# A change to a kernel

A Trainium2 kernel in raw Bass. Each change is traced through the code before it is run; then its result is given, and at the end why.

## The inputs

From the reference program:

~~~python
D_MODEL = 1024
BATCH = 1
SEQ = 512
DEPTH = 1
N_META = 16
GRID_W = 64
NA_WIN_ROWS = 8
NA_WIN_COLS = 16
NA_HEADS = 8
NA_HEAD_DIM = 64
NA_WIDTH = NA_HEADS * NA_HEAD_DIM
GLA_HEADS = 4
GLA_DK = 64
GLA_DV = 128
GLA_KW = GLA_HEADS * GLA_DK
GLA_VW = GLA_HEADS * GLA_DV
GLA_GATE_RANK = 16
GLA_GATE_TAU = 16.0
GLA_CHUNK = 64
MIX_WIDTH = NA_WIDTH + GLA_VW
IN_COLS = 3 * NA_WIDTH + 2 * GLA_KW + 2 * GLA_VW + 2 * GLA_GATE_RANK
D_FF = 2816
CONV_W = 3
RMS_EPS = 1e-6
N_HEADS = 8
HEAD_DIM = 64
ATTN_WIDTH = N_HEADS * HEAD_DIM
IDX_HEADS = 8
IDX_DIM = 64
TOPK_MAX = 256
Q_BLOCK = 128
CONV_CH = 512
CONV_WIDTH = 31
D_FF_2 = -(-8 * D_MODEL // (3 * 256)) * 256
N_MOD = 6
EPS = 1e-6
_drawn_inputs = setup_inputs
def setup_inputs(seed=0):
    out = dict(first_inputs(seed))
    for name, value in second_inputs(seed + 1).items():
        if name != "x":
            out[name + "_2"] = value
    return out
def setup_inputs(seed=0):
    import zlib
    import numpy as np
    out = dict(_drawn_inputs(seed))
    spreads = {}
    factors = {'ffn_conv_b': 3.201,
     'norm_mix_g_2': 8.0,
     'b_dw_2': 23.913,
     'conv_ln_g_2': 37.753,
     'conv_ln_b_2': 39.032,
     'norm_ffn_g_2': 8.0,
     'b_ada_2': 4.335,
     'norm_final_g_2': 7.697}
    for name, (base, spread) in spreads.items():
        noise = np.random.default_rng([zlib.crc32(name.encode()), seed]).standard_normal(out[name].shape)
        drawn = base * np.exp(spread * noise) if base else spread * noise
        out[name] = __import__('jax').numpy.asarray(drawn.astype(out[name].dtype))
    for name, factor in factors.items():
        out[name] = (out[name] * factor).astype(out[name].dtype)
    return out
~~~

## The kernel

This version passes the check below. Parts that the changes do not touch are left out, as marked.

~~~python
import numpy as np
import concourse.bass as bass
from concourse import mybir
from contextlib import ExitStack
F32 = mybir.dt.float32
F32R = mybir.dt.float32r
I32 = mybir.dt.int32
ALU = mybir.AluOpType
ACT = mybir.ActivationFunctionType
AX = mybir.AxisListType
P = 128
D = 1024
# ... lines 13 to 45 left out
UNITS = [("z", 1), ("q_gl", 2), ("k_gl", 2), ("v_gl", 4), ("q_na", 4), ("k_na", 4), ("v_na", 4),
         ("g_gl", 4), ("w_o", 8), ("ffn_in", 2 * JF), ("ffn_out", 24),
         ("u2", 8), ("qi2", 4), ("ki2", 1), ("wi2", 1), ("q2", 4), ("k2", 4), ("v2", 4),
         ("ga2", 8), ("gb2", 8), ("proj2", 8), ("out2", 8), ("ffn_in2", 2 * JF), ("ffn_out2", 24)]
# ... lines 50 to 67 left out
def build(nc, wstream, ada, hT, vecs, consts, masks, scanm, bias, up, out):
    ctx = ExitStack()
    with ctx:
# ... lines 71 to 87 left out
        ones = sb("ones", [P, P], at); at += 512
# ... lines 89 to 93 left out
        def v(name, k=0, n=1):
            return vec[:, VCOL[name] + k:VCOL[name] + k + n]
        csilu = small[:, 0:8]
# ... lines 97 to 144 left out
        sc = sb("sc", [P, 3, 2, 400], arena(QGL))
        vT = sb("vT", [P, 4, T], arena(TX))
        pt = sb("pt", [P, 2, 2, 512], arena(QGL + 9600))
        otok = sb("otok", [P, 2, 512], arena(QGL + 17792))
        osq = sb("osq", [P, 512], arena(QGL + 21888))
        yhi = sb("yhi", [P, JF, SEQ], arena(0), F32R)
        ylo = sb("ylo", [P, JF, SEQ], arena(45056), F32R)
        FB = 90112
        av = sb("av", [P, 3, FT + 4], arena(FB))
        ag = sb("ag", [P, 3, FT + 4], arena(FB + 6240))
        tv = sb("tv", [P, 3, SEQ], arena(FB + 12480))
        tg = sb("tg", [P, 3, SEQ], arena(FB + 18624))
        yf = sb("yf", [P, 3, SEQ], arena(FB + 24768))
        m1 = sb("m1", [P, KD, FT], arena(0))
        sq2 = sb("sq2", [P, 2, T], arena(FB))
        ub2 = sb("ub2", [P, 2, T], arena(FB + 4224))
        rstd2 = sb("rstd2", [P, T], arena(FB + 8448))
        m2 = sb("m2", [P, KD, SEQ], U_AT)
        ada_in = sb("ada_in", [P, ADA_RING, 1024], U_AT + 16384)
        ada_acc = sb("ada_acc", [P, NMOD * 1024], arena(FB))
        sq3 = sb("sq3", [P, 2, SEQ], arena(FB + 24768))
        rstd3 = sb("rstd3", [P, SEQ], arena(FB + 28864))
        ub3 = sb("ub3", [P, 2, SEQ], arena(0))
        z2 = sb("z2", [P, 4, CONV_W - 1 + SEQ], arena(0))
        ch = sb("ch", [P, 4, SEQ], arena(0), F32R)
        cacc = sb("cacc", [P, 4, SEQ], arena(8704))
        cl = sb("cl", [P, 4, SEQ], arena(8704), F32R)
        sgm = sb("sgm", [P, 2, SEQ], arena(16896))
        rt = sb("rt", [P, 2, SEQ], arena(16896))
        q2 = sb("q2_", [P, 4, SEQ], arena(20992))
        k2 = sb("k2_", [P, 4, SEQ], arena(29184))
        qi2 = sb("qi2_", [P, 4, SEQ], arena(37376))
        ki2 = sb("ki2_", [P, SEQ], arena(45568))
        v2 = sb("v2_", [P, 4, 512], arena(47616))
        mh = sb("mh", [P, KD, SEQ], arena(20992), F32R)
        ml = sb("ml", [P, KD, SEQ], arena(72320), F32R)
        yab = sb("yab", [P, 4, SEQ], arena(47616))
        wi2 = sb("wi2_", [P, 4, 8], arena(55808))
        sga = sb("sga", [P, KD, SEQ], arena(55936))
        sgb = [sb("sgb0", [P, 4, SEQ], arena(37376)), sb("sgb1", [P, 4, SEQ], arena(109696))]
        scb = sb("scb", [P, 1152], arena(72320))
        S2 = sb("S2", [P, 3, SEQ], arena(76928))
        pt2 = sb("pt2", [P, 2, SEQ], arena(83072))
        otok2 = sb("otok2", [P, 512], arena(87168))
        sq4 = sb("sq4", [P, 2, T], arena(76928))
        ub4 = sb("ub4", [P, 2, T], arena(81152))
        rstd4 = sb("rstd4", [P, T], arena(85376))
        dtab = sb("dtab", [P, 896], arena(89216))
        caus = sb("caus", [P, P], arena(92800))
        ah = sb("ah", [P, 4, SEQ], arena(93312), F32R)
        al = sb("al", [P, 4, SEQ], arena(101504), F32R)
        v2T = sb("v2T", [P, 4, SEQ], arena(93312))
        wi2T = sb("wi2T", [8, SEQ], arena(101504))
        lnt = sb("lnt", [P, 2, SEQ], arena(109696))
        lnr = sb("lnr", [P, SEQ], arena(113792))
        res = sb("res", [P, KD, SEQ], U_AT)
        G = ctx.enter_context(nc.psum_tensor("G", [P, 2, 2, 512], F32))
        B4 = ctx.enter_context(nc.psum_tensor("B4", [P, 4, 512], F32))
        def norm_halves(W):
            return (1, W) if W <= 512 else (2, W // 2)
        ROWS4 = [(0, META + SEQ // 2), (META + SEQ // 2, SEQ // 2)]
        NORMS = {"mix_pre": (0, T), "mix_post": (1, FT), "ffn_pre": (2, FT), "ffn_post": (3, SEQ),
                 "mix2": (4, SEQ), "ffn2": (5, SEQ), "final": (6, SEQ)}
        ADDED = ("mix_post", "ffn_post", "ffn2", "final")
        SPLITS = {"mix_pre": 0, "mix": 1, "ffn_pre": 2, "mix2": 3, "ffn2": 4}
        def ada_pieces(c):
            return range(min(NMOD * KD, 7 * c), min(NMOD * KD, 7 * (c + 1)))
        GLA_FIRST = (4, 5, 6, 7, 0, 1, 2, 3)
        def unadded(norm):
            return sum(1 for n, (r, _w) in NORMS.items() if n not in ADDED and r < NORMS[norm][0])
        def scratch(norm):
            return {"mix_pre": (sq1, ub1, rstd1), "ffn_post": (sq3, ub3, rstd3),
                    "mix2": (sq4, ub4, rstd4)}.get(norm, (sq2, ub2, rstd2))
        block = ctx.enter_context(nc.Block())
# ... lines 219 to 227 stand in the diff
                sp.dma_start(raw[:, i, :], wstream[bass.ds(n, 1), :, :].rearrange("a p n -> p (a n)"))\
                    .then_inc(s[f"unit_in{i}"], 16)
            for n in range(RING):
                load_unit(n, n, None)
            sp.dma_start(ident[:, :], consts[:, 0:P]).then_inc(s["ident_in"], 16)
            sp.dma_start(scan_keep[:, :, :], scanm).then_inc(s["gla_in"], 16)
            sp.dma_start(upt[:, :], up).then_inc(s["up_in"], 16)
            sp.dma_start(gmask[:, :, :], masks).then_inc(s["gmask_in"], 16)
            sp.dma_start(biasn[:, :, :], bias).then_inc(s["bias_in"], 16)
            sp.dma_start(wmask[:, :, :], consts[:, 2 * P:2 * P + 192].rearrange("p (a w) -> p a w", a=4))\
                .then_inc(s["wmask_in"], 16)
            with sp.Fori(1, NUNIT // RING) as i:
                for r in range(RING):
                    load_unit(RING * i + r, r, RING * i + r - (RING - 1))
            for n in range(NUNIT // RING * RING, NUNIT):
                load_unit(n, n % RING, n - (RING - 1))
            for k in range(KD):
                sp.wait_ge(s["res_done"], k + 1)
                sp.dma_start(out[:, k, :], res[:, k, :]).then_inc(s["stored"], 16)
            sp.wait_ge(s["stored"], 16 * KD)
        @block.gpsimd
        def _(pool):
            pool.memset(one_col[:, :], 1.0).then_inc(s["one_col"], 1)
            pool.wait_ge(s["one_col"], 1)
            def split_unit(n, i, arrived):
                pool.wait_ge(s[f"unit_in{i}"], arrived)
                pool.tensor_tensor(whi[:, i, :], raw[:, i, :], one_col[:, 0:1].broadcast_to([P, BLK * P]),
                                   ALU.mult).then_inc(s["unit_hi"], 1)
                pool.wait_ge(s["unit_hi"], n + 1)
                pool.tensor_tensor(wlo[:, i, :], raw[:, i, :], whi[:, i, :].bitcast(F32), ALU.subtract)\
                    .then_inc(s["unit_split"], 1)
            for n in range(RING):
                split_unit(n, n, 16)
            with pool.Fori(1, NUNIT // RING) as i:
                for r in range(RING):
                    pool.wait_ge(s["unit_used"], RING * i + r - (RING - 1))
                    split_unit(RING * i + r, r, 16 * i + 16)
            for n in range(NUNIT // RING * RING, NUNIT):
                pool.wait_ge(s["unit_used"], n - (RING - 1))
                split_unit(n, n % RING, 16 * (n // RING) + 16)
        @block.tensor
        def _(pe):
            def sums(norm, between=None):
                r, W = NORMS[norm]
                nh, hw = norm_halves(W)
                if norm in ADDED:
                    pe.wait_ge(s["sq_added"], (KD - 1) * (ADDED.index(norm) + 1))
                    for x in range(nh):
                        last = pe.matmul(B4[:, x, 0:hw], ones[:, :], scratch(norm)[2][:, x * hw:(x + 1) * hw],
                                         start=True, stop=True)
                    last.then_inc(s["ss_ps"], 1)
                    return
                for k in range(KD):
                    pe.wait_ge(s["sq_done"], KD * r + k + 1)
                    for x in range(nh):
                        last = pe.matmul(B4[:, x, 0:hw], ones[:, :], scratch(norm)[0][:, k % 2, x * hw:(x + 1) * hw],
                                         start=(k == 0), stop=(k == KD - 1))
                    last.then_inc(s["sq_used"], 1)
                    if between:
                        between(k)
            def split_ready(group, k):
                pe.wait_ge(s["ulo_done"], KD * SPLITS[group] + k + 1)
            def unit_ready(n):
                pe.wait_ge(s["unit_split"], n + 1)
            def tile_free(t, at_least=2):
                pe.wait_ge(s["evac_done"], t - 1)
            def product(dst, slot, blocks, hi, lo, off, W, first=True, last=True, ready=None, halves=None):
                nh, hw = norm_halves(W)
                halves = halves or [(x * hw, hw) for x in range(nh)]
                for i, (b, k) in enumerate(blocks):
                    if ready:
                        ready(k)
                    for j, (w, u) in enumerate(((whi, hi), (whi, lo), (wlo, hi))):
                        for x, (x0, xw) in enumerate(halves):
# ... lines 302 to 313 left out
            pe.wait_ge(s["ones_in"], 16)
# ... lines 315 to 397 left out
                for par in range(2):
                    for hp in range(2):
                        hh = 2 * hp + par
                        pe.matmul(G[:, i % 2, par, hp * P:hp * P + n], vgl[0:n, i, hh * DV:(hh + 1) * DV],
                                  Amat[0:n, i % 2, (2 * par + hp) * P:(2 * par + hp) * P + n],
                                  start=True, stop=False)
                        for x, c in enumerate(chunks):
                            cn, ct = chunk_place(c)[2:]
                            for d in range(2):
                                last = pe.matmul(G[:, i % 2, par, hp * P + x * CHUNK:hp * P + x * CHUNK + cn],
                                                 S[par * DK:(par + 1) * DK, d, c, hp, :],
                                                 qdec[par * DK:(par + 1) * DK, 2 * d + hp, ct:ct + cn],
                                                 start=False, stop=(d == 1 and x == len(chunks) - 1))
                last.then_inc(s["ogl_ps"], 1)
            pe.wait_ge(s["state_done"], 4 * (NCHUNK - 1))
            gla_scores(0)
            for i in range(5):
                if i < 4:
                    gla_scores(i + 1)
                gla_values(i)
            pe.wait_ge(s["ogl_done"], 5)
            pe.wait_ge(s["amat_done"], 5)
            for hh in range(GLA_H):
                pe.wait_ge(s["gsq_done"], hh + 1)
                for x in range(2):
                    bank = B4[:, 2 * (hh % 2) + x, 0:T // 2] if hh < 2 else G[:, hh % 2, x, 0:T // 2]
                    last = pe.matmul(bank, ones[:, :], gsq[:, hh, x * (T // 2):(x + 1) * (T // 2)],
                                     start=True, stop=True)
                last.then_inc(s["gss_ps"], 1)
            def na_scores(st):
                a, hp = st // 4, st % 4
                c0, W = na_window(a)
                if st >= 2:
                    pe.wait_ge(s["na_s"], st - 1)
                else:
                    pe.wait_ge(s["gln_done"], st + 1)
                for par in range(2):
                    bank = 2 * (st % 2) + par
                    q = qna[par * DH:(par + 1) * DH, hp, META + P * a:META + P * (a + 1)]
                    pe.matmul(B4[:, bank, 0:8 * W], q,
                              kna[par * DH:(par + 1) * DH, hp, META + 8 * c0:META + 8 * (c0 + W)],
                              start=True, stop=True)
                    last = pe.matmul(B4[:, bank, 8 * W:8 * W + META], q, kna[par * DH:(par + 1) * DH, hp, 0:META],
                                     start=True, stop=True)
                last.then_inc(s["na_s_ps"], 1)
            def na_transposes(st):
                nb = na_window(st // 4)[1] // 16
                W = 16 * nb
                if st >= 1:
                    pe.wait_ge(s["na_pt0"], st)
                    pe.wait_ge(s["na_pt1"], st)
                for par in range(2):
                    pe.wait_ge(s["na_p"], 2 * st + par + 1)
                    for b in range(nb):
                        pe.transpose(G[:, 0, par, b * P:(b + 1) * P], sc[:, st % 3, par, b * P:(b + 1) * P], ident[:, :])
                    pe.transpose(G[0:META, 0, par, 384:512], sc[:, st % 3, par, 8 * W:8 * W + META], ident[:, :])\
                        .then_inc(s["na_t_ps"], 1)
            def na_values(st):
                a, hp = st // 4, st % 4
                c0, W = na_window(a)
                nb = W // 16
                for par in range(2):
                    hh = 2 * hp + par
                    pe.wait_ge(s["na_pt1" if par else "na_pt0"], st + 1)
                    if st % 4 == 0 and par == 0 and a >= 2:
                        pe.wait_ge(s["na_evac"], a - 1)
                    for b in range(nb):
                        pe.matmul(G[:, 1, a % 2, hh * DH:(hh + 1) * DH], pt[:, st % 2, par, b * P:(b + 1) * P],
                                  vna[:, c0 // 16 + b, hh * DH:(hh + 1) * DH], start=(b == 0), stop=False)
                    pe.matmul(G[:, 1, a % 2, hh * DH:(hh + 1) * DH], pt[0:META, st % 2, par, 384:512],
                              vna[0:META, 4, hh * DH:(hh + 1) * DH], start=False, stop=True)\
                        .then_inc(s["na_o_ps"], 1)
            def na_turn(a, n=P):
                bank = G[:, 1, a % 2] if a < 3 else B4[:, 3 if a == 3 else 0]
                pe.wait_ge(s["na_otok"], a + 1)
# ... lines 473 to 481 stand in the diff
                    na_transposes(st - 1)
                if 2 <= st <= 17:
                    na_values(st - 2)
                if st >= 8 and st % 4 == 0:
                    na_turn(st // 4 - 2)
                if st == 16:
                    pe.wait_ge(s["na_s"], 15)
                    for par in range(2):
                        for hp in range(4):
                            last = pe.matmul(B4[0:META, par, hp * META:(hp + 1) * META],
                                             qna[par * DH:(par + 1) * DH, hp, 0:META],
                                             kna[par * DH:(par + 1) * DH, hp, 0:META], start=True, stop=True)
                    last.then_inc(s["meta_s_ps"], 1)
                if st == 17:
                    pe.wait_ge(s["meta_e"], 1)
                    pe.wait_ge(s["na_s"], 16)
                    for hh in range(NA_H):
                        last = pe.transpose(B4[0:META, 2, hh * META:(hh + 1) * META],
                                            sc[0:META, 1, 0, hh * META:(hh + 1) * META], ident[0:META, 0:META])
                    last.then_inc(s["meta_t_ps"], 1)
                if st == 18:
                    pe.wait_ge(s["meta_pt"], 1)
                    pe.wait_ge(s["na_evac"], 3)
                    for hh in range(NA_H):
                        i = 4 * (hh % 2) + hh // 2
                        last = pe.matmul(G[0:META, 1, 0, hh * DH:(hh + 1) * DH], pt[0:META, 0, 0, i * META:(i + 1) * META],
                                         vna[0:META, 4, hh * DH:(hh + 1) * DH], start=True, stop=True)
                    last.then_inc(s["na_o_ps"], 1)
            na_turn(4, META)
            for i in range(8):
                fm_tile(U0["w_o"] + i, T0["w_o"] + i, FT0, FT, group="mix" if i == 0 else None, order=GLA_FIRST)
            sums("mix_post")
            sums("ffn_pre")
            def ffn_pair(name, p, x, group=None, W=FT):
                for half in range(2):
                    n = U0[name] + 2 * p + half
                    t = T0[name] + 2 * p + half
                    pe.wait_ge(s["unit_split"], n + 1)
                    pe.wait_ge(s["evac_done"], t - 1)
                    product(G[:, (T0[name] + half) % 2], (U0[name] + 2 * x + half) % RING, [(k, k) for k in range(KD)],
                            uhi, ulo, 0, W,
                            ready=(lambda k: split_ready(group, k)) if group and half == 0 else None)\
                        .then_inc(s["unit_used"], 1)
            def ffn_in(name, group, W):
                for p in range(4):
                    ffn_pair(name, p, p, group if p == 0 else None, W)
                with pe.Fori(0, (JF - 4) // 3) as i:
                    for r in range(3):
                        ffn_pair(name, 3 * i + 4 + r, 4 + r, None, W)
            def ffn_out(name):
                done = JF * (0 if name == "ffn_out" else 1)
                def two_tiles(i, ready=None):
                    for r in range(2):
                        for x in range(3):
                            pe.wait_ge(s["unit_split"], 6 * i + (U0[name] + 3 * r + x + 1))
                            if x == 0:
                                pe.wait_ge(s["evac_done"], 2 * i + (T0[name] + r - 1))
                            ks = range(BLK * x, min(BLK * (x + 1), JF))
                            product(G[:, (T0[name] + r) % 2], (U0[name] + 3 * r + x) % RING,
                                    [(k - BLK * x, k) for k in ks], yhi, ylo, 0, SEQ, first=(x == 0), last=(x == 2),
                                    ready=(lambda k: pe.wait_ge(s["ylow_done"], done + k + 1))
                                    if ready and r == 0 else None)\
                                .then_inc(s["unit_used"], 1)
                two_tiles(0, True)
                with pe.Fori(1, KD // 2) as i:
                    two_tiles(i)
            ffn_in("ffn_in", "ffn_pre", FT)
            ffn_out("ffn_out")
            sums("ffn_post")
            def modulate(first, last):
                for m in range(first, last):
                    ins = pe.matmul(B4[:, 2 if m < MOD_MIX else 3, m:m + 1], ada_acc[:, m * P:(m + 1) * P], ones[:, 0:1],
                                    start=True, stop=True)
                if last in (MOD_MIX, NMOD * KD):
# ... lines 556 to 564 left out
            for i in range(4):
                fm_tile(U0["qi2"] + i, T0["qi2"] + i, 0, SEQ)
            fm_tile(U0["ki2"], T0["ki2"], 0, SEQ)
            fm_tile(U0["wi2"], T0["wi2"], 0, SEQ)
            for name in ("q2", "k2", "v2"):
                for i in range(4):
                    fm_tile(U0[name] + i, T0[name] + i, 0, SEQ)
                    if name == "q2" and i == 1:
                        for f in range(4):
                            last = pe.transpose(B4[:, 0, 8 * f:8 * f + 8], wi2T[:, f * P:(f + 1) * P], ident[0:8, 0:8])
                        last.then_inc(s["wi2_ps"], 1)
            def gate_tile(name, i):
                fm_tile(U0[name] + i, T0[name] + i, 0, SEQ)
            gate_tile("ga2", 0)
            pe.wait_ge(s["wi2_done"], 1)
            pe.wait_ge(s["evac_done"], T0["v2"] + 4)
            for i in range(4):
                for f in range(4):
                    last = pe.transpose(B4[:, i, f * P:(f + 1) * P], v2T[:, f, i * P:(i + 1) * P], ident[:, :])
                last.then_inc(s["v2_ps"], 1)
            for e in range(24):
                b, j = 1 + e // 8, e % 8
                par = j % 2
                if e < 4:
                    pe.wait_ge(s["v2_done"], e + 1)
                else:
                    pe.wait_ge(s["relu_done"], e - 3)
                pe.matmul(B4[:, e % 4, 0:P * (b + 1)], qi2[par * 64:(par + 1) * 64, j // 2, P * b:P * (b + 1)],
                          ki2[par * 64:(par + 1) * 64, 0:P * (b + 1)], start=True, stop=True)\
                    .then_inc(s["idx_ps"], 1)
                if e % 6 == 5:
                    gate_tile("ga2", e // 6 + 1)
            pe.wait_ge(s["relu_done"], 24)
            for j in range(4):
                pe.wait_ge(s["conv31_done"], j + 1)
                last = pe.matmul(B4[:, 0, :], ones[:, :], cacc[:, j, :], start=(j == 0), stop=(j == 3))
            last.then_inc(s["ln_ps"], 1)
            gate_tile("ga2", 5)
            for j in range(4):
                pe.wait_ge(s["lnsq_done"], j + 1)
                last = pe.matmul(B4[:, 1, :], ones[:, :], lnt[:, j % 2, :], start=(j == 0), stop=(j == 3))
                last.then_inc(s["lnsq_used"], 1)
            for i in range(6, 8):
                gate_tile("ga2", i)
            def scores2(q):
                b, hh = q // 8, q % 8
                par = hh % 2
                if q >= 2:
                    pe.wait_ge(s["s2_read"], q - 1)
                elif q == 0:
                    pe.wait_ge(s["ln_read"], 1)
                    pe.wait_ge(s["lnv_read"], 1)
                pe.matmul(B4[:, q % 2, 0:P * (b + 1)], q2[par * 64:(par + 1) * 64, hh // 2, P * b:P * (b + 1)],
                          k2[par * 64:(par + 1) * 64, hh // 2, 0:P * (b + 1)], start=True, stop=True)\
                    .then_inc(s["s2_ps"], 1)
            def transposes2(q):
                b = q // 8
                pe.wait_ge(s["p2_done"], q + 1)
                if q >= 2:
                    pe.wait_ge(s["pt2_done"], q - 1)
                for c in range(b + 1):
                    last = pe.transpose(G[:, q % 2, 1, c * P:(c + 1) * P], S2[:, q % 3, c * P:(c + 1) * P], ident[:, :])
                last.then_inc(s["t2_ps"], 1)
            def values2(q):
                b, hh = q // 8, q % 8
                pe.wait_ge(s["pt2_done"], q + 1)
                if hh == 0 and b >= 2:
                    pe.wait_ge(s["al_done"], 4 * (b - 1))
                for c in range(b + 1):
                    last = pe.matmul(B4[:, 2 + b % 2, hh * 64:(hh + 1) * 64], pt2[:, q % 2, c * P:(c + 1) * P],
                                     v2[:, c, hh * 64:(hh + 1) * 64], start=(c == 0), stop=(c == b))
                last.then_inc(s["o2_ps"], 1)
            def turn2(b):
                pe.wait_ge(s["otok2_done"], b + 1)
# ... lines 639 to 649 stand in the diff
                    values2(q - 2)
                if q >= 12 and q % 8 == 4:
                    turn2(q // 8 - 1)
            for i in range(8):
                n, hi, lo = U0["proj2"] + i, (ah, ch)[i % 2], (al, cl)[i % 2]
                unit_ready(n)
                if i == 0:
                    pe.wait_ge(s["al_done"], 16)
                    pe.wait_ge(s["evac_done"], T0["proj2"])
                if i == 1:
                    pe.wait_ge(s["cl_done"], 4)
                for ct in range(2):
                    t = T0["proj2"] + 2 * i + ct
                    pe.wait_ge(s["evac_done"], t - 3)
                    last = product(G[:, t % 2, (t // 2) % 2:(t // 2) % 2 + 1], n % RING, [(4 * ct + k, k) for k in range(4)],
                                   hi, lo, 0, SEQ)
                last.then_inc(s["unit_used"], 1)
            for i in range(8):
                n, t = U0["out2"] + i, T0["out2"] + i
                unit_ready(n)
                tile_free(t)
                if i < 2:
                    pe.wait_ge(s["evac_done"], T0["out2"])
                product(G[:, t % 2], n % RING, [(k, k) for k in range(KD)], mh, ml, 0, SEQ,
                        ready=(lambda k: pe.wait_ge(s["ml_done"], k + 1)) if i == 0 else None)\
                    .then_inc(s["unit_used"], 1)
            sums("ffn2")
            ffn_in("ffn_in2", "ffn2", SEQ)
            ffn_out("ffn_out2")
            sums("final")
        @block.scalar
        def _(act):
            def ln_and_exp():
                nc.scalar.preload_act_table_set("natural_log_exp_and_others")
            def squares(norm, src, ready):
                for k in range(KD):
                    ready(k)
                    square(norm, k, src(k))
            def square(norm, k, src):
                r, W = NORMS[norm]
                if k >= 2:
                    if norm in ADDED:
                        act.wait_ge(s["sq_added"], (KD - 1) * ADDED.index(norm) + k - 1)
                    else:
                        act.wait_ge(s["sq_used"], KD * unadded(norm) + k - 1)
                act.activation(scratch(norm)[0][:, k % 2, 0:W], src, ACT.Square).then_inc(s["sq_done"], 1)
            def root(norm):
                r, W = NORMS[norm]
                nh, hw = norm_halves(W)
                rstd = scratch(norm)[2]
                if norm in ADDED:
                    act.wait_ge(s["ss_ps"], ADDED.index(norm) + 1)
                else:
                    act.wait_ge(s["sq_used"], KD * (unadded(norm) + 1))
                act.activation(rstd[:, 0:W].rearrange("p (x w) -> p x w", x=nh), B4[:, 0:nh, 0:hw], ACT.Ln,
                               bias=v("eps"), scale=1.0 / D).then_inc(s["ln_done"], 1)
                act.wait_ge(s["ln_done"], r + 1)
                act.activation(rstd[:, 0:W], rstd[:, 0:W], ACT.Exp, scale=-0.5).then_inc(s["rstd_done"], 1)
            def high(group, norm, off, shift=None):
                W = NORMS[norm][1]
                for k in range(KD):
                    act.wait_ge(s["u_done"], KD * {"mix_pre": 0, "ffn_pre": 1, "mix2": 2, "ffn2": 3}[norm] + k + 1)
                    if shift is None:
                        ins = act.activation(uhi[:, k, off:off + W], scratch(norm)[1][:, k % 2, 0:W], ACT.Copy)
                    else:
                        ins = act.activation(uhi[:, k, off:off + W], scratch(norm)[1][:, k % 2, 0:W], ACT.Identity,
                                             bias=shift(k))
                    ins.then_inc(s["uhi_done"], 1)
            def tile_ready(n):
                act.wait_ge(s["unit_used"], n + 1)
            def evac(name, i, dst, func=ACT.Copy, rows=P, W=T, **kw):
                n, t = U0[name] + i, T0[name] + i
                nh, hw = norm_halves(W)
                tile_ready(n)
# ... lines 724 to 734 stand in the diff
            for i in range(2):
                evac("q_gl", i, qgl[:, i, :])
            for i in range(2):
                evac("k_gl", i, kgl[:, i, :])
            def gate(j):
                b = j % 2
                act.wait_ge(s["gate_x"], j + 1)
                act.activation(te[:, b, :], tx[:, b, :], ACT.Abs).then_inc(s["act_step"], 1)
                act.wait_ge(s["act_step"], 2 * j + 1)
                act.activation(te[:, b, :], te[:, b, :], ACT.Exp, scale=-1.0).then_inc(s["act_step"], 1)
                act.wait_ge(s["act_step"], 2 * j + 2)
                act.activation(te[:, b, :], te[:, b, :], ACT.Ln, bias=1.0).then_inc(s["gate_ln"], 1)
                act.wait_ge(s["gate_b"], 2 * j + 1)
                act.activation(te[:, b, :], kend[:, j, :], ACT.Exp, scale=1.0 / 16).then_inc(s["gate_eb"], 1)
                ends = (META - 1, META + CHUNK - 1) if j < 2 else (0, META)
                act.activation(dec[:, j, 0:1], kend[:, j, ends[0]:ends[0] + 1], ACT.Exp, scale=1.0 / 16)
                act.activation(dec[:, j, 1:NCHUNK], kend[:, j, ends[1]:ends[1] + CHUNK * (NCHUNK - 2) + 1:CHUNK], ACT.Exp,
                               scale=1.0 / 16)
                act.wait_ge(s["gate_used"], 2 * j + 1)
                act.activation(te[:, b, :], kend[:, j, :], ACT.Exp, scale=-1.0 / 16).then_inc(s["gate_eb"], 1)
                act.wait_ge(s["gate_b"], 2 * j + 2)
                act.activation(tx[:, b, :], tx[:, b, :], ACT.Exp, scale=1.0 / 16).then_inc(s["gate_ed"], 1)
            ln_and_exp()
            for i in range(4):
                gate(i)
                evac("v_gl", i, vglT[:, i, :])
            def evac_columns(name, i, dst):
                t = T0[name] + i
                tile_ready(U0[name] + i)
                to = dst[:, META:T].rearrange("p (c r) -> p r c", r=GRID_R)
                act.activation(dst[:, 0:META], G[:, t % 2, 0, 0:META], ACT.Copy)
                act.activation(to[:, 0:4, :], G[:, t % 2, 0, META:META + 256].rearrange("p (r c) -> p r c", r=4), ACT.Copy)
                act.activation(to[:, 4:8, :], G[:, t % 2, 1, 0:256].rearrange("p (r c) -> p r c", r=4), ACT.Copy)\
                    .then_inc(s["evac_done"], 1)
            def vgl_evac(i):
                n = P if i < 4 else META
                act.wait_ge(s["vgl_ps"], i + 1)
                act.activation(vgl[0:n, i, :], B4[0:n, i % 4, :], ACT.Copy).then_inc(s["vgl_done"], 1)
            for i in range(4):
                evac_columns("q_na", i, qna[:, i, :])
            for i in range(4):
                evac_columns("k_na", i, kna[:, i, :])
                vgl_evac(i)
            act.wait_ge(s["kend_done"], 4)
            for i in range(4):
# ... lines 780 to 785 stand in the diff
                n = P if i < 4 else META
                act.wait_ge(s["by_token_ps"], i + 1)
                act.activation(vna[0:n, i, :], B4[0:n, i % 4, :], ACT.Copy).then_inc(s["by_token_done"], 1)
            ln_and_exp()
            for i in range(5):
                n = P if i < 4 else META
                act.wait_ge(s["by_token_ps"], i + 6)
                if i == 0:
                    act.wait_ge(s["unit_used"], U0["g_gl"] + 4)
                act.activation(kendT[0:n, i, :], B4[0:n, (i + 5) % 4, :], ACT.Copy).then_inc(s["by_token_done"], 1)
            for i in range(5):
                n, t0 = (P, META + P * i) if i < 4 else (META, 0)
                act.wait_ge(s["ogl_ps"], i + 1)
                for par in range(2):
                    ins = act.activation(oT[:, par:4:2, t0:t0 + n],
                                         G[:, i % 2, par, 0:2 * P].rearrange("p (a n) -> p a n", a=2)[:, :, 0:n], ACT.Copy)
                ins.then_inc(s["ogl_done"], 1)
            act.wait_ge(s["ogl_done"], 5)
            for hh in range(GLA_H):
                act.activation(gsq[:, hh, :], oT[:, hh, :], ACT.Square).then_inc(s["gsq_done"], 1)
            for hh in range(GLA_H):
                act.wait_ge(s["gss_ps"], hh + 1)
                src = B4[:, 2 * (hh % 2):2 * (hh % 2) + 2, 0:T // 2] if hh < 2 else G[:, hh % 2, :, 0:T // 2]
                act.activation(grs[:, hh, :].rearrange("p (x w) -> p x w", x=2), src, ACT.Ln,
                               bias=v("eps"), scale=1.0 / DV).then_inc(s["gln_done"], 1)
            act.wait_ge(s["gln_done"], 4)
            act.activation(grs[:, :, :], grs[:, :, :], ACT.Exp, scale=-0.5).then_inc(s["grs_done"], 1)
            def na_exp(st):
                a = st // 4
                W = na_window(a)[1]
                act.wait_ge(s["na_nmx"], st + 1)
                if st % 4 == 0 and a >= 2:
                    act.wait_ge(s["na_rinv"], a - 1)
                for par in range(2):
                    hh = 2 * (st % 4) + par
                    act.activation(sc[:, st % 3, par, 0:8 * W + META], sc[:, st % 3, par, 0:8 * W + META], ACT.Exp,
                                   bias=nmx[:, 2 * (st % 3) + par:2 * (st % 3) + par + 1],
                                   accum_out=row_sum[:, a % 2, hh:hh + 1]).then_inc(s["na_p"], 1)
            def na_turned(a, n=P):
                act.wait_ge(s["na_turned"], a + 1)
                bank = G[:, 1, a % 2] if a < 3 else B4[:, 3 if a == 3 else 0]
                for f in range(4):
                    if a < 4:
                        dst = onaT[:, f, META:T].rearrange("p (r c) -> p c r", r=GRID_R)[:, 16 * a:16 * a + 16, :]
                        src = bank[:, f * P:(f + 1) * P].rearrange("p (c r) -> p c r", r=GRID_R)
                    else:
                        dst, src = onaT[:, f, 0:META], bank[:, f * P:f * P + n]
                    ins = act.activation(dst, src, ACT.Copy, scale=v("na_gain", f))
                ins.then_inc(s["na_evac"], 1)
            def na_root(a, n=P):
                act.wait_ge(s["na_o_scaled"], a + 1)
                if a >= 2:
                    act.wait_ge(s["na_otok"], a - 1)
                if a >= 1:
                    act.wait_ge(s["na_ss"], a)
                act.activation(osq[0:n], otok[0:n, a % 2, :], ACT.Square, accum_out=na_ssum[0:n, a % 2:a % 2 + 1]).then_inc(s["na_ss"], 1)
                act.wait_ge(s["na_ss"], a + 1)
                act.activation(na_rstd[0:n, a % 2:a % 2 + 1], na_ssum[0:n, a % 2:a % 2 + 1], ACT.Ln, bias=vec[0:n, VCOL["eps"]:VCOL["eps"] + 1],
                               scale=1.0 / 512).then_inc(s["na_ln"], 1)
                act.wait_ge(s["na_ln"], a + 1)
                act.activation(na_rstd[0:n, a % 2:a % 2 + 1], na_rstd[0:n, a % 2:a % 2 + 1], ACT.Exp, scale=-0.5).then_inc(s["na_rstd"], 1)
            def na_pt_evac(st):
                nb = na_window(st // 4)[1] // 16
                act.wait_ge(s["na_t_ps"], 2 * st + 1)
                if st >= 2:
                    act.wait_ge(s["na_o_ps"], 2 * st - 3)
                act.activation(pt[:, st % 2, 0, 0:nb * P], G[:, 0, 0, 0:nb * P], ACT.Copy)
                act.activation(pt[0:META, st % 2, 0, 384:512], G[0:META, 0, 0, 384:512], ACT.Copy).then_inc(s["na_pt0"], 1)
            for st in range(21):
                if 1 <= st <= 16:
                    na_pt_evac(st - 1)
                if st < 16:
                    na_exp(st)
                if 6 <= st <= 18 and st % 4 == 2:
                    na_root(st // 4 - 1)
# ... lines 861 to 932 left out
            act.dma_start(dtab[:, :], consts[:, 576:576 + 896]).then_inc(s["dtab_in"], 16)
            act.dma_start(caus[:, :], consts[:, 448:576]).then_inc(s["caus_in"], 16)
# ... lines 935 to 979 left out
            for j in range(4):
# ... lines 981 to 983 left out
                act.activation(lnt[:, j % 2, :], cacc[:, j, :], ACT.Silu, bias=v("ln_b", j)).then_inc(s["silu_done"], 1)
# ... lines 985 to 1004 left out
            for q in range(37):
                if q < 32 and q % 4 == 1:
# ... lines 1007 to 1009 left out
                    evac("gb2", i, sgb[i // 4][:, i % 4, :], W=SEQ)
# ... lines 1011 to 1020 left out
            act.wait_ge(s["evac_done"], T0["gb2"] + 8)
# ... lines 1022 to 1053 left out
            def ffn2_act(p, x, early):
                if not early:
                    act.wait_ge(s["yf_done"], p + (JF - 2))
                ffn_evac("ffn_in2", p, x, 0, tv[:, x, :], ACT.Silu, W=SEQ)
# ... lines 1058 to 1067 left out
        def _(dve):
# ... lines 1069 to 1299 left out
            dve.wait_ge(s["csilu"], 1)
            for c in range(KD):
                for m in ada_pieces(c):
# ... lines 1303 to 1305 left out
                    if k == 0:
                        ins = dve.tensor_scalar(acc, ada_in[:, m % ADA_RING, :], csilu[:, k:k + 1], None, ALU.mult)
                    else:
                        dve.wait_ge(s["ada_used"], m - NMOD + 1)
                        ins = dve.scalar_tensor_tensor(acc, ada_in[:, m % ADA_RING, :], csilu[:, k:k + 1], acc,
# ... lines 1311 to 1476 left out
def layout(x):
# ... lines 1478 to 1513 left out
    onesm = np.ones((P, P), np.float32)
# ... lines 1515 to 1523 left out
    consts = np.ascontiguousarray(np.concatenate([ident, onesm, wmask.reshape(P, -1), causal, dist], 1))
    same = (p[:, None] // CHUNK) == (p[None] // CHUNK)
    masks = np.stack([same & (p[:, None] <= p[None]), same & (p[:, None] > p[None])], 1).astype(np.int32)
    keep = np.ones((P, 2, T), np.float32)
# ... lines 1528 to 1539 left out
    return {"wstream": stream, "ada": ada, "hT": h, "vecs": vecs, "consts": consts, "masks": masks,
# ... lines 1541 to 1552 left out
~~~

## The check

Each version is built for the chip and then run in the instruction-level simulator with its race detector on. The run must end, and the outputs must be finite and agree with the reference within bounds. A version can fail by a data race, a semaphore race, a deadlock, NaN or inf, wrong values, a read of memory that it has not written, or a refusal by the build. The simulator fills memory that was never written with NaN and refuses most reads of bytes that still belong to an earlier tile. The race detector takes semaphore waits and drains, with what follows from them, as order. Queue order serves between TensorE's matmuls and transposes, except in the row-tile case below; on another engine it does not order a compute instruction's write after an earlier compute instruction's read, whatever the distance. It also counts as data races, when nothing orders them, two engines on one PSUM bank and 32-partition quadrant, reads included; two matmuls from different row tiles of one tiling mode into one bank and quadrant; and two Pool instructions in which different Q7 cores both read or both write the same 16 partitions, the cores being counted from each operand's start partition. A wait on an engine's compute instruction covers its earlier compute instructions. Most reads of SBUF or PSUM bytes last written under another tensor's name are refused, padding included.

## Change 1, to the kernel above

~~~diff
--- before.py
+++ after.py
@@ -219,9 +219,10 @@
         @block.sync
         def _(sp):
             for k in range(KD):
-                sp.dma_start(h[:, k, :], hT[:, k, :]).then_inc(s[f"h_in{k % 2}"], 16)
+                sp.dma_start(h[:, k, :], hT[:, k, :]).then_inc(s[f"h_in{k}"], 16)
+                if k == 0:
+                    sp.dma_start(ones[:, :], consts[:, P:2 * P]).then_inc(s["ones_in"], 16)
             sp.dma_start(vec[:, :], vecs).then_inc(s["vec_in"], 16)
-            sp.dma_start(ones[:, :], consts[:, P:2 * P]).then_inc(s["ones_in"], 16)
             def load_unit(n, i, wait):
                 if wait is not None:
                     sp.wait_ge(s["unit_split"], wait)
@@ -473,9 +474,10 @@
                 for f in range(4):
                     last = pe.transpose(bank[:, f * P:f * P + n], otok[0:n, a % 2, f * P:(f + 1) * P], ident[0:n, 0:n])
                 last.then_inc(s["na_turned"], 1)
+            na_scores(0)
             for st in range(21):
-                if st < 16:
-                    na_scores(st)
+                if st < 15:
+                    na_scores(st + 1)
                 if st == 1:
                     pe.wait_ge(s["gln_done"], 4)
                 if 1 <= st <= 16:
@@ -639,11 +641,12 @@
                 for f in range(4):
                     last = pe.transpose(B4[:, 2 + b % 2, f * P:(f + 1) * P], otok2[:, f * P:(f + 1) * P], ident[:, :])
                 last.then_inc(s["turned2"], 1)
+            scores2(0)
             for q in range(37):
-                if q < 32:
-                    scores2(q)
-                    if q % 4 == 1:
-                        gate_tile("gb2", q // 4)
+                if q < 31:
+                    scores2(q + 1)
+                if q < 32 and q % 4 == 1:
+                    gate_tile("gb2", q // 4)
                 if 1 <= q <= 32:
                     transposes2(q - 1)
                 if 2 <= q <= 33:
@@ -724,11 +727,10 @@
                 act.activation(dst.rearrange("p (x w) -> p x w", x=nh), G[0:rows, t % 2, 0:nh, 0:hw], func, **kw)\
                     .then_inc(s["evac_done"], 1)
             def h_here(k):
-                act.wait_ge(s[f"h_in{k % 2}"], 16 * (k // 2) + 16)
-            act.wait_ge(s["vec_in"], 16)
-            act.activation(csilu, v("c", 0, 8), ACT.Silu).then_inc(s["csilu"], 1)
+                act.wait_ge(s[f"h_in{k}"], 16)
             ln_and_exp()
             squares("mix_pre", lambda k: h[:, k, :], h_here)
+            act.wait_ge(s["vec_in"], 16)
             root("mix_pre")
             high("mix_pre", "mix_pre", 0)
             evac("z", 0, zT[:, :], rows=32)
@@ -780,6 +782,7 @@
                 evac_columns("v_na", i, vT[:, i, :])
                 if i == 0:
                     vgl_evac(4)
+            act.activation(csilu, v("c", 0, 8), ACT.Silu).then_inc(s["csilu"], 1)
             for i in range(4):
                 evac("g_gl", i, sg[:, i, :], ACT.Silu)
             for i in range(5):
~~~

### Trace

1. The hunks, in order.
- Hunk 1 (SP): `h[:, k, :]` loads now increment `h_in{k}` (k = 0..7) instead of `h_in{k % 2}`; the `ones` load moves to just after k = 0.
- Hunk 2 (PE): `na_scores(0)` is issued before the loop, and trip st issues `na_scores(st + 1)`. Touches `B4` banks 0..3, `na_s`, `gln_done`, `na_s_ps`.
- Hunk 3 (PE): the same shift for `scores2`. Touches `B4` banks 0/1, `s2_read`, `ln_read`, `lnv_read`, `s2_ps`, and the order against `gate_tile("gb2")`.
- Hunk 4 (ACT): `h_here` waits `h_in{k} >= 16`; the `vec_in` wait moves behind `squares`; the `csilu` Silu leaves.
- Hunk 5 (ACT): the `csilu` Silu lands before the `g_gl` evacuations.

2. Semaphores `h_in0`..`h_in7`. Do the names exist in `s`? The creation of `s` is left out, so this cannot be read. Each semaphore now receives exactly one DMA, total 16, and `act.wait_ge(s[f"h_in{k}"], 16)` matches it. Does another engine still wait on the old counts, such as `h_in0 >= 64`? No printed PE, Pool or ACT line does. The DVE body is left out. A DVE read of `h[:, k]` behind `rstd_done` would be covered, since `root` follows all eight `h_here` waits.

3. `ones`: same DMA, same semaphore, and `pe.wait_ge(s["ones_in"], 16)` is unchanged. Closed.

4. `vec` on ACT. `square` reads only `src` and writes `sq1`; no `vec` operand. The first reader is `bias=v("eps")` in `root("mix_pre")`, directly after the moved `act.wait_ge(s["vec_in"], 16)`. The Silu reading `v("c", 0, 8)` is later still. A DVE read that follows `rstd_done` still inherits the wait.

5. `csilu` moved. It writes `small[:, 0:8]`; the reader is behind `dve.wait_ge(s["csilu"], 1)` at line 1300, which leads into the `ada` pieces. The Silu has no wait of its own, so it cannot close a cycle unless DVE line 1300 precedes something ACT needs before hunk 5; ACT there needs only `gate_x`, `gate_b`, `gate_used`, `kend_done` and PE tiles from the early phase. Its neighbours are `evac_columns("v_na", 3, ...)` writing `vT` and `evac("g_gl", 0, ...)` writing `sg`, both other tensors, and `ln_and_exp()` follows the Silu group as before.

6. `na_scores` banks. Score s uses banks `2 * (s % 2) + par`.
- `na_scores(0)`: same position in PE order as before, banks 0/1, waits `gln_done >= 1` (the Ln reading banks 0:2).
- st = 0: `na_scores(1)`, banks 2/3, `gln_done >= 2`.
- st = 1: `na_scores(2)` waits `na_s >= 1`, then `gln_done >= 4`, then `na_transposes(0)`.
- st = 7: `na_scores(8)`, banks 0/1, `na_s >= 7`.
- st = 14: `na_scores(15)`, banks 2/3, `na_s >= 14`.
All sixteen scores are issued, each with its own bank wait, so the write-after-read guard travels with the call. The other `B4` users: st = 16 writes banks 0/1 after `na_s >= 15` (score 14 read); st = 17 writes bank 2 after `na_s >= 16`; `na_turn(3)` at st = 20 writes bank 3 behind that; `na_turn(4, META)` after the loop writes bank 0 after `na_otok >= 5`. Turns at st = 8, 12, 16 use `G[:, 1, a % 2]`. No collision arises.

7. Does the earlier wait deadlock? In trip st PE now needs `na_s >= st`, DVE's read of score st - 1, before `na_transposes(st - 1)`. Those transposes already waited `na_p >= 2(st - 1) + 1`, which `na_exp(st - 1)` gives after `na_nmx >= st`, a DVE statistic over `sc` of score st - 1. The values in `sc` come from that DVE read of the banks. So the new wait is for an event already needed at that point of PE order, and no cycle is added.

8. Did DVE's write of `sc[:, s % 3]` lean on `na_s_ps` for order? The slot's earlier reader is `na_transposes(s - 3)`. Before: score s at trip s, after `transposes(s - 2)` at trip s - 1. Now: score s at trip s - 1, after `transposes(s - 3)` at trip s - 2. For s = 3: `transposes(0)` at trip 1, `na_scores(3)` at trip 2. For s = 15: `transposes(12)` at trip 13, score at trip 14. A wait on the score's increment covers the earlier PE instructions, so the three-slot ring holds exactly. For `nmx[:, 2 * (s % 3) + par]`, the old reader `na_exp(s - 3)` is awaited by `transposes(s - 3)` through `na_p`, both halves; the chain reaches DVE the same way.

9. `scores2` and `S2`. Score q writes bank `q % 2` after `s2_read >= q - 1`.
- `scores2(0)` keeps its place with `ln_read` and `lnv_read`, which cover banks 0 and 1; `scores2(1)` follows at once, as it effectively did, trip 0 having nothing else.
- q = 1: `scores2(2)` waits `s2_read >= 1`, before `transposes2(0)`, which waits `p2_done >= 1` on the same score.
- q = 30: `scores2(31)`, bank 1, `s2_read >= 30`.
`S2[:, q % 3]`: `transposes2(q - 3)` runs at trip q - 2, score q at trip q - 1, so reuse stays ordered. `values2` and `turn2` use banks 2/3 only.

10. Order against `gate_tile("gb2", i)` at trip 4i + 1. Now `scores2(4i + 2)` stands before it and waits for the read of score 4i. Can that read depend on the gate tile? ACT evacuates `gb2` at its own trip 4i + 1, waiting `unit_used`. The read of score 4i precedes its softmax, which `transposes2(4i)` needs in the same PE trip. In the old order score 4i was issued a trip before the gate tile. The body lines that place the read and the exponent within the ACT and DVE trips are left out. A cycle needs the read of score 4i to sit behind ACT's trip 4i + 1 evacuation; with the `S2` slot guarded by `transposes2(4i - 3)`, issued at PE trip 4i - 2, no printed line requires that. The gate tile's order against `transposes2`, which shares `G`, is unchanged.

11. Operands, shapes and space: no new tensor, no new operand kind, six more semaphores against the 256 on the core, of which some are reserved. The Trainium skill, "DMA: Bandwidth & Descriptors", asks for one semaphore per in-flight buffer, which hunk 1 now follows.

12. Weighing. No printed line yields a fault. The riskiest new access is DVE's refill of `sc` and `S2` one trip sooner; it is closed by PE order, `na_transposes(st - 1)` standing before the next trip's `na_scores(st + 1)`. Residual risk lies in unprinted lines: the creation of `h_in2`..`h_in7`, old DVE waits on `h_in`, and the place of the score read relative to the `gb2` evacuation. The forecast is a pass.

Verdict before the run: it passes the check (chance of passing: 66 in 100).

### Result

The version passed the check.

## Why change 1 passed

A near version failed with a semaphore race:

~~~text
SemaphoreRace: Activation (I-6655) waits for semaphore $100 h_in0 >= 16, which can be met by SP (I-149) (incremented it to 16) and also by SP (I-156) (incremented it to 64): on hardware the wait may pass after either.
~~~

From that version to this one:

~~~diff
--- before.py
+++ after.py
@@ -220,5 +220,5 @@
         def _(sp):
             for k in range(KD):
-                sp.dma_start(h[:, k, :], hT[:, k, :]).then_inc(s[f"h_in{k % 2}"], 16)
+                sp.dma_start(h[:, k, :], hT[:, k, :]).then_inc(s[f"h_in{k}"], 16)
                 if k == 0:
                     sp.dma_start(ones[:, :], consts[:, P:2 * P]).then_inc(s["ones_in"], 16)
@@ -475,7 +475,8 @@
                     last = pe.transpose(bank[:, f * P:f * P + n], otok[0:n, a % 2, f * P:(f + 1) * P], ident[0:n, 0:n])
                 last.then_inc(s["na_turned"], 1)
+            na_scores(0)
             for st in range(21):
-                if st < 16:
-                    na_scores(st)
+                if st < 15:
+                    na_scores(st + 1)
                 if st == 1:
                     pe.wait_ge(s["gln_done"], 4)
@@ -641,9 +642,10 @@
                     last = pe.transpose(B4[:, 2 + b % 2, f * P:(f + 1) * P], otok2[:, f * P:(f + 1) * P], ident[:, :])
                 last.then_inc(s["turned2"], 1)
+            scores2(0)
             for q in range(37):
-                if q < 32:
-                    scores2(q)
-                    if q % 4 == 1:
-                        gate_tile("gb2", q // 4)
+                if q < 31:
+                    scores2(q + 1)
+                if q < 32 and q % 4 == 1:
+                    gate_tile("gb2", q // 4)
                 if 1 <= q <= 32:
                     transposes2(q - 1)
@@ -726,5 +728,5 @@
                     .then_inc(s["evac_done"], 1)
             def h_here(k):
-                act.wait_ge(s[f"h_in{k % 2}"], 16 * (k // 2) + 16)
+                act.wait_ge(s[f"h_in{k}"], 16)
             ln_and_exp()
             squares("mix_pre", lambda k: h[:, k, :], h_here)
~~~

The place most likely to break was the `h` load once `act.wait_ge(s["vec_in"], 16)` moved behind `squares`. The near version has that move but keeps `then_inc(s[f"h_in{k % 2}"], 16)`. Four DMAs (k = 0, 2, 4, 6) are then in flight on `h_in0`, total 64. The message says that `h_in0 >= 16` can be met by I-149 (to 16) or by I-156 (to 64), likely the k = 0 and k = 6 loads.

The rule comes from the message and agrees with the Trainium skill, "DMA: Bandwidth & Descriptors": when DMAs in flight share a semaphore, a later one's early completions can fill a count below their total; the page's cure is a semaphore of its own for each in-flight buffer.

The starting kernel has the same shared lines and passed. The `vec_in` wait, on a DMA issued after all eight `h` loads, stood before the first `h_here` and likely protected them in the checker. That page says HWDGE completion is not FIFO per issuing engine, its case being a later k = 1 DMA behind an earlier k = 16 one; the `h` and `vec` loads both span 128 partitions, 16 engines each.

Here `then_inc(s[f"h_in{k}"], 16)` and `act.wait_ge(s[f"h_in{k}"], 16)` give each wait exactly one producer. The earlier score calls carry their bank waits with them, `na_s >= st - 1` and `s2_read >= q - 1`.

The trace in hindsight. Step 2 decided it: one DMA per `h_in{k}`, total 16. Step 4 checked only the `vec` readers and missed that the moved `vec_in` wait likely also covered the shared `h_in` counts; step 12 ranked the `sc` and `S2` refill as riskiest.

Step 12 is off by one: `na_scores(st + 1)` stands before `na_transposes(st - 1)` in the same trip st, and the next trip's call is `na_scores(st + 2)`. Step 8 gives that order correctly, so the slot guard holds. Step 5's list of what ACT needs before hunk 5 leaves out `u_done`, awaited in `high`; its conclusion stands. Step 7's count, `na_s >= st` for the read of score st - 1, is right.

Steps 2, 5, 7, 8 and 10 rested on left-out lines. The pass settles them for the simulator: `h_in2` to `h_in7` exist, no stale `h_in` count is awaited, and no cycle forms with the `gb2` evacuation.

To carry over. When a wait near a group of DMA loads is moved or removed, check whether it also covered semaphores shared by several DMAs in flight. List every DMA that can meet each remaining threshold; each increment that the wait does not count should be ordered after the wait or after the increments that it counts.
